# MoE expert-pair loop on TensorE: split into up and down phases with the next pair's gather issued inside the current down projection, b_down staging moved, and weight loads of one early pair made finer

A Trainium2 kernel in raw Bass, reviewed for correctness before it was run.

## The reference

~~~python
import jax, jax.numpy as jnp
from jax import lax
import numpy as np
D_MODEL = 1024
BATCH = 1
SEQ = 256
DEPTH = 1
CHUNK = 64
N_MEM = 256
EPS = 1e-6
ROPE_THETA = 10000.0
RET_HEADS = 4
RET_DK = 64
RET_DV = 128
SWA_HEADS = 4
SWA_KV_HEADS = 2
SWA_DH = 64
SWA_WINDOW = 128
SWA_WIN_CHUNKS = SWA_WINDOW // CHUNK
MEM_HEADS = 4
MEM_DH = 64
N_EXPERTS = 32
TOP_K = 4
D_EXPERT = D_MODEL
SWIGLU_LIMIT = 7.0
SWIGLU_ALPHA = 1.702
MOE_BLOCK = 256
RET_QK_W = RET_HEADS * RET_DK
RET_V_W = RET_HEADS * RET_DV
SWA_Q_W = SWA_HEADS * SWA_DH
SWA_KV_W = SWA_KV_HEADS * SWA_DH
MEM_Q_W = MEM_HEADS * MEM_DH
MEM_KV_W = 2 * MEM_HEADS * MEM_DH
MIX_WIDTH = RET_V_W + SWA_Q_W + MEM_Q_W
IN_SPLITS = (RET_QK_W, RET_QK_W, RET_V_W, RET_V_W, SWA_Q_W, SWA_KV_W, SWA_KV_W, MEM_Q_W)
IN_WIDTH = RET_QK_W * 2 + RET_V_W * 2 + SWA_Q_W + SWA_KV_W * 2 + MEM_Q_W
kernel_name = "hybrid_retention_swa_memory_moe_block"
def rms_norm(x, g):
    xf = x.astype(jnp.float32)
    y = xf * lax.rsqrt(jnp.mean(xf * xf, axis=-1, keepdims=True) + EPS)
    return (y * g.astype(jnp.float32)).astype(x.dtype)
def rope_tables(positions, dim):
    inv = ROPE_THETA ** (-jnp.arange(0, dim, 2, dtype=jnp.float32) / dim)
    ang = positions.astype(jnp.float32)[..., None] * inv
    return jnp.cos(ang), jnp.sin(ang)
def apply_rope(x, cos, sin):
    x1, x2 = jnp.split(x.astype(jnp.float32), 2, axis=-1)
    c = cos[:, :, None, :]
    s = sin[:, :, None, :]
    return jnp.concatenate([x1 * c - x2 * s, x2 * c + x1 * s], axis=-1).astype(x.dtype)
def retention(q, k, v, g, positions):
    B, S = q.shape[0], q.shape[1]
    nc = S // CHUNK
    f32 = jnp.float32
    cos, sin = rope_tables(positions, RET_DK)
    q = apply_rope(q, cos, sin).astype(f32)
    k = apply_rope(k, cos, sin).astype(f32) * (RET_DK ** -0.5)
    log_gamma = jnp.log1p(-(2.0 ** (-5.0 - jnp.arange(RET_HEADS, dtype=f32))))
    idx = jnp.arange(CHUNK, dtype=f32)
    intra = jnp.exp(log_gamma[:, None, None] * jnp.abs(idx[:, None] - idx[None, :]))
    q_dec = jnp.exp(log_gamma[:, None] * (idx + 1.0)[None, :]).T
    k_dec = jnp.exp(log_gamma[:, None] * (CHUNK - 1.0 - idx)[None, :]).T
    chunk_dec = jnp.exp(log_gamma * CHUNK)
    qc = q.reshape(B, nc, CHUNK, RET_HEADS, RET_DK)
    kc = k.reshape(B, nc, CHUNK, RET_HEADS, RET_DK)
    vc = v.astype(f32).reshape(B, nc, CHUNK, RET_HEADS, RET_DV)
    scores = jnp.einsum('bnihd,bnjhd->bnhij', qc, kc) * intra
    o_intra = jnp.einsum('bnhij,bnjhe->bnihe', scores, vc)
    kv = jnp.einsum('bnjhd,bnjhe->bnhde', kc * k_dec[None, None, :, :, None], vc)
    def step(state, kv_n):
        return state * chunk_dec[None, :, None, None] + kv_n, state
    _, prev = lax.scan(step, jnp.zeros((B, RET_HEADS, RET_DK, RET_DV), f32), jnp.moveaxis(kv, 1, 0))
    prev = jnp.moveaxis(prev, 0, 1)
    o_inter = jnp.einsum('bnihd,bnhde->bnihe', qc * q_dec[None, None, :, :, None], prev)
    o = (o_intra + o_inter).reshape(B, S, RET_HEADS, RET_DV)
    o = o * lax.rsqrt(jnp.mean(o * o, axis=-1, keepdims=True) + EPS)
    o = jax.nn.silu(g.astype(f32)) * o
    return o.reshape(B, S, RET_V_W).astype(v.dtype)
def sliding_window_attention(q, k, v, q_gain, k_gain, sinks, positions):
    B, S = q.shape[0], q.shape[1]
    nc = S // CHUNK
    grp = SWA_HEADS // SWA_KV_HEADS
    f32 = jnp.float32
    cos, sin = rope_tables(positions, SWA_DH)
    q = apply_rope(rms_norm(q, q_gain), cos, sin)
    k = apply_rope(rms_norm(k, k_gain), cos, sin)
    qc = q.astype(f32).reshape(B, nc, CHUNK, SWA_KV_HEADS, grp, SWA_DH)
    kc = k.astype(f32).reshape(B, nc, CHUNK, SWA_KV_HEADS, SWA_DH)
    vc = v.astype(f32).reshape(B, nc, CHUNK, SWA_KV_HEADS, SWA_DH)
    pad = SWA_WIN_CHUNKS - 1
    pw = ((0, 0), (pad, 0), (0, 0), (0, 0), (0, 0))
    kp = jnp.pad(kc, pw)
    vp = jnp.pad(vc, pw)
    kb = jnp.concatenate([kp[:, w:w + nc] for w in range(SWA_WIN_CHUNKS)], axis=2)
    vb = jnp.concatenate([vp[:, w:w + nc] for w in range(SWA_WIN_CHUNKS)], axis=2)
    logits = jnp.einsum('bnihgd,bnjhd->bnhgij', qc, kb) * (SWA_DH ** -0.5)
    key_chunk = (jnp.arange(nc)[:, None] - pad
                 + (jnp.arange(SWA_WIN_CHUNKS * CHUNK) // CHUNK)[None, :])
    valid = key_chunk >= 0
    logits = jnp.where(valid[None, :, None, None, None, :], logits, -jnp.inf)
    sink = sinks.astype(f32).reshape(SWA_KV_HEADS, grp)[None, None, :, :, None, None]
    m = jnp.maximum(jnp.max(logits, axis=-1, keepdims=True), sink)
    p = jnp.exp(logits - m)
    attn = p / (jnp.sum(p, axis=-1, keepdims=True) + jnp.exp(sink - m))
    o = jnp.einsum('bnhgij,bnjhd->bnihgd', attn, vb)
    return o.reshape(B, S, SWA_Q_W).astype(v.dtype)
def memory_attention(q, mk, mv, q_gain, k_gain):
    B, S = q.shape[0], q.shape[1]
    f32 = jnp.float32
    qn = rms_norm(q, q_gain).astype(f32)
    kn = rms_norm(mk, k_gain).astype(f32)
    logits = jnp.einsum('bshd,bmhd->bhsm', qn, kn) * (MEM_DH ** -0.5)
    attn = jax.nn.softmax(logits, axis=-1)
    o = jnp.einsum('bhsm,bmhd->bshd', attn, mv.astype(f32))
    return o.reshape(B, S, MEM_Q_W).astype(mv.dtype)
def moe_ffn(h, w_router, b_router, w_up, b_up, w_down, b_down):
    B, S, D = h.shape
    T = B * S
    TK = T * TOP_K
    ht = h.reshape(T, D)
    logits = (ht @ w_router + b_router).astype(jnp.float32)
    top_val, top_idx = lax.top_k(logits, TOP_K)
    gates = jax.nn.softmax(top_val, axis=-1)
    flat_e = top_idx.reshape(TK).astype(jnp.int32)
    flat_t = jnp.arange(TK, dtype=jnp.int32) // TOP_K
    flat_g = gates.reshape(TK)
    order = jnp.argsort(flat_e)
    se = flat_e[order]
    counts = jnp.zeros((N_EXPERTS,), jnp.int32).at[flat_e].add(1)
    starts = jnp.cumsum(counts) - counts
    padded = ((counts + MOE_BLOCK - 1) // MOE_BLOCK) * MOE_BLOCK
    pad_ends = jnp.cumsum(padded)
    pad_starts = pad_ends - padded
    dest = pad_starts[se] + (jnp.arange(TK, dtype=jnp.int32) - starts[se])
    n_rows = ((TK + MOE_BLOCK - 1) // MOE_BLOCK) * MOE_BLOCK + N_EXPERTS * MOE_BLOCK
    n_blocks = n_rows // MOE_BLOCK
    row_tok = jnp.full((n_rows,), T, jnp.int32).at[dest].set(flat_t[order])
    row_gate = jnp.zeros((n_rows,), jnp.float32).at[dest].set(flat_g[order])
    block_e = jnp.minimum(
        jnp.searchsorted(pad_ends, jnp.arange(n_blocks, dtype=jnp.int32) * MOE_BLOCK, side='right'),
        N_EXPERTS - 1).astype(jnp.int32)
    h_pad = jnp.concatenate([ht, jnp.zeros((1, D), ht.dtype)], axis=0)
    def expert_block(args):
        e, tok, gate = args
        xb = h_pad[tok]
        hu = xb @ w_up[e] + b_up[e]
        x_glu, x_lin = jnp.split(hu, 2, axis=-1)
        x_glu = jnp.minimum(x_glu, SWIGLU_LIMIT)
        x_lin = jnp.clip(x_lin, -SWIGLU_LIMIT, SWIGLU_LIMIT)
        act = x_glu * jax.nn.sigmoid(SWIGLU_ALPHA * x_glu) * (x_lin + 1.0)
        y = act @ w_down[e] + b_down[e]
        return y * gate[:, None].astype(y.dtype)
    y = lax.map(expert_block, (block_e, row_tok.reshape(n_blocks, MOE_BLOCK),
                               row_gate.reshape(n_blocks, MOE_BLOCK)))
    out = jax.ops.segment_sum(y.reshape(n_rows, D), row_tok, num_segments=T + 1)[:T]
    return out.reshape(B, S, D).astype(h.dtype)
def setup_inputs(seed: int = 0) -> dict:
    key = jax.random.key(seed)
    ks = jax.random.split(key, 24)
    f32 = jnp.float32
    nrm = lambda k, shape, s: jax.random.normal(k, shape, f32) * s
    gain = lambda k, shape: 1.0 + 0.02 * jax.random.normal(k, shape, f32)
    x = jax.random.normal(ks[0], (BATCH, SEQ, D_MODEL), f32)
    mem = jax.random.normal(ks[1], (BATCH, N_MEM, D_MODEL), f32)
    offsets = jax.random.randint(ks[2], (BATCH, 1), 0, 64, dtype=jnp.int32) * CHUNK
    positions = (offsets + jnp.arange(SEQ, dtype=jnp.int32)[None, :]).astype(jnp.int32)
    return {
        "x": x,
        "mem": mem,
        "positions": positions,
        "g_mix": gain(ks[3], (DEPTH, D_MODEL)),
        "g_mem": gain(ks[4], (DEPTH, D_MODEL)),
        "w_in": nrm(ks[5], (DEPTH, D_MODEL, IN_WIDTH), D_MODEL ** -0.5),
        "w_mem_kv": nrm(ks[6], (DEPTH, D_MODEL, MEM_KV_W), D_MODEL ** -0.5),
        "swa_q_gain": gain(ks[7], (DEPTH, SWA_DH)),
        "swa_k_gain": gain(ks[8], (DEPTH, SWA_DH)),
        "swa_sinks": nrm(ks[9], (DEPTH, SWA_HEADS), 0.5),
        "mem_q_gain": gain(ks[10], (DEPTH, MEM_DH)),
        "mem_k_gain": gain(ks[11], (DEPTH, MEM_DH)),
        "w_out": nrm(ks[12], (DEPTH, MIX_WIDTH, D_MODEL), MIX_WIDTH ** -0.5),
        "g_ffn": gain(ks[13], (DEPTH, D_MODEL)),
        "w_router": nrm(ks[14], (DEPTH, D_MODEL, N_EXPERTS), D_MODEL ** -0.5),
        "b_router": nrm(ks[15], (DEPTH, N_EXPERTS), 0.01),
        "w_up": nrm(ks[16], (DEPTH, N_EXPERTS, D_MODEL, 2 * D_EXPERT), D_MODEL ** -0.5),
        "b_up": nrm(ks[17], (DEPTH, N_EXPERTS, 2 * D_EXPERT), 0.01),
        "w_down": nrm(ks[18], (DEPTH, N_EXPERTS, D_EXPERT, D_MODEL), D_EXPERT ** -0.5),
        "b_down": nrm(ks[19], (DEPTH, N_EXPERTS, D_MODEL), 0.01),
    }
def reference(x, mem, positions, g_mix, g_mem, w_in, w_mem_kv, swa_q_gain, swa_k_gain, swa_sinks,
              mem_q_gain, mem_k_gain, w_out, g_ffn, w_router, b_router, w_up, b_up, w_down, b_down):
    B, S = x.shape[0], x.shape[1]
    split_at = []
    acc = 0
    for w in IN_SPLITS[:-1]:
        acc += w
        split_at.append(acc)
    for l in range(DEPTH):
        h = rms_norm(x, g_mix[l])
        proj = h @ w_in[l]
        rq, rk, rv, rg, sq, sk, sv, mq = jnp.split(proj, split_at, axis=-1)
        mkv = rms_norm(mem, g_mem[l]) @ w_mem_kv[l]
        mk, mv = jnp.split(mkv, 2, axis=-1)
        n_mem = mem.shape[1]
        o_ret = retention(rq.reshape(B, S, RET_HEADS, RET_DK), rk.reshape(B, S, RET_HEADS, RET_DK),
                          rv.reshape(B, S, RET_HEADS, RET_DV), rg.reshape(B, S, RET_HEADS, RET_DV),
                          positions)
        o_swa = sliding_window_attention(sq.reshape(B, S, SWA_HEADS, SWA_DH),
                                         sk.reshape(B, S, SWA_KV_HEADS, SWA_DH),
                                         sv.reshape(B, S, SWA_KV_HEADS, SWA_DH),
                                         swa_q_gain[l], swa_k_gain[l], swa_sinks[l], positions)
        o_mem = memory_attention(mq.reshape(B, S, MEM_HEADS, MEM_DH),
                                 mk.reshape(B, n_mem, MEM_HEADS, MEM_DH),
                                 mv.reshape(B, n_mem, MEM_HEADS, MEM_DH),
                                 mem_q_gain[l], mem_k_gain[l])
        x = x + jnp.concatenate([o_ret, o_swa, o_mem], axis=-1) @ w_out[l]
        x = x + moe_ffn(rms_norm(x, g_ffn[l]), w_router[l], b_router[l], w_up[l], b_up[l],
                        w_down[l], b_down[l])
    return x
_drawn_inputs = setup_inputs
def setup_inputs(seed=0):
    import zlib
    import numpy as np
    out = dict(_drawn_inputs(seed))
    spreads = {}
    factors = {'g_mem': 7.977,
     'swa_q_gain': 19.191,
     'swa_k_gain': 27.685,
     'swa_sinks': 8.0,
     'mem_q_gain': 6.196,
     'mem_k_gain': 5.577,
     'b_up': 36.727,
     'b_down': 42.49,
     'g_ffn': 4.505,
     'b_router': 7.242}
    for name, (base, spread) in spreads.items():
        noise = np.random.default_rng([zlib.crc32(name.encode()), seed]).standard_normal(out[name].shape)
        drawn = base * np.exp(spread * noise) if base else spread * noise
        out[name] = __import__('jax').numpy.asarray(drawn.astype(out[name].dtype))
    for name, factor in factors.items():
        out[name] = (out[name] * factor).astype(out[name].dtype)
    return out
~~~

## The kernel before

This version passed the check below.

Parts that the change does not touch are left out, as marked.

~~~python
from contextlib import ExitStack
import numpy as np
import concourse.bass as bass
from concourse import mybir
P = 128
CHUNK = 64
EPS = 1e-6
ROPE_THETA = 10000.0
RET_HEADS, RET_DV = 4, 128
SWA_HEADS, SWA_KV_HEADS = 4, 2
MEM_HEADS = 4
DH = 64
TOP_K = 4
LIMIT = 7.0
ALPHA = 1.702
SCALE = DH ** -0.5
MASKED = -1e30
FAR = 1e9
GONE = 3.0e38
SLOTS = 64
RING = 12
SLOT_COLS = 4096
# ... lines 23 to 25 left out
ALU = mybir.AluOpType
ACT = mybir.ActivationFunctionType
AX_X = mybir.AxisListType.X
TWO_PI_HI = 6.28125
TWO_PI_MID = float(np.float32(np.round((2 * np.pi - TWO_PI_HI) * 2.0 ** 20) / 2.0 ** 20))
TWO_PI_LO = float(np.float32(2 * np.pi - TWO_PI_HI - TWO_PI_MID))
ROUND = 12582912.0
PI = float(np.float32(np.pi)) - 2.0 ** -22
CONST_WIDTHS = {"ident": P, "iota": SLOTS, "half": 2, "row": 18, "before": P, "inv": DH // 2, "band": 6, "dist": 3 * P}
CONST_AT = {}
CONST_COLS = 0
# ... lines 37 to 39 left out
KEPT_CONSTS, EARLY_CONSTS = CONST_AT["row"][1], CONST_AT["before"][1]
ROW_WIDTHS = {"swa_q": DH, "swa_k": DH, "mem_q": DH, "mem_k": DH, "sinks": SWA_HEADS, "b_router": 32}
ROW_AT = {}
ROW_COLS = 0
# ... lines 44 to 71 left out
def layer_kernel(nc, x, mem, x_turned, mem_turned, positions, w_mq, w_in, w_mem_kv, small_params, w_out_rows, w_router, w_moe, b_up,
                 b_down, constants, out):
    _, S, D = x.shape
    E = w_router.shape[2]
    F = b_up.shape[2] // 2
    TILES = S // P
    KD = D // P
    KF = F // P
    PAIRS = E // 2
    BLOCKS = S // SLOTS
    N = 512
    MQ_BANKS = RV_BANKS = RET_O_BANKS = (2, 7)
    MIXED_BANKS = (0, 1, 3, 4)
    HEAD_BANKS = (5, 6, 0, 1)
    RET_BANKS = (2, 7, 3, 4)
    H2_BANKS, H2_LAST = (2, 7, 5, 6), 3
    ROUTE_BANKS = (2, 5)
    FIRST_GATHER_BANKS, GATHER_BANKS = (6, 7), (1, 3)
    DOWN_BANKS, TURN_BANKS, BACK_BANK = (0, 2), (0, 1), 2
    RESULT_BANKS = (4, 5, 6, 7)
    assert (S, D, F, E) == (256, 1024, 1024, P // 4) and mem.shape[1] == S
    MIX_CHUNKS = 8
    UP_CHUNKS = KD
    DOWN_CHUNKS = KF // 2
    PAIR_CHUNKS = UP_CHUNKS + DOWN_CHUNKS
    TWOS = PAIR_CHUNKS // 2
    assert RING == PAIR_CHUNKS
    FIRST_ORDER = (0, 1, 4, 5, 2, 3, 6, 7, 8, 9, 10, 11)
    SECOND_PIECES = {0: (0, 1, 2, 4), 1: (0, 2, 4), 4: (0, 2, 4), 5: (0, 2, 4)}
    SINGLES, LATE_SLOT = 10, 10
    TWO_LOADS = [int(sum(1 + (j == LATE_SLOT) + (len(SECOND_PIECES[j]) - 1 if j in SECOND_PIECES else 1 if j < SINGLES else 0.5)
                         for j in (2 * d, 2 * d + 1))) for d in range(TWOS)]
    FIRST_PIECES = (0, 1, 2, 4, 6, KD)
    GAIN_COLS = 3 * KD
    FILLING = 8
    with ExitStack() as ctx:
        def sb(name, shape, dt=F32):
            return ctx.enter_context(nc.sbuf_tensor(name, shape, dt))
        def sem(name):
            return ctx.enter_context(nc.semaphore(name))
        psum = ctx.enter_context(nc.psum_tensor("psum", [P, 8, N], F32))
# ... lines 113 to 227 left out
        swa_w_in = [sem(f"swa_w_in{i}") for i in range(len(FIRST_PIECES) - 1)]
        bup_in, bdown_in, out_written = sem("bup_in"), sem("bdown_in"), sem("out_written")
        w_mq_in, w_mem_in = sem("w_mq_in"), sem("w_mem_in")
        w_group_in, w_out_in = [sem(f"w_group_in{n}") for n in range(3)], [sem(f"w_out_in{n}") for n in range(2)]
# ... lines 232 to 235 left out
        half_used = sem("half_used")
        slot_used = sem("slot_used")
        dve_step, pool_step = sem("dve_step"), sem("pool_step")
        squares = {n: sem(f"squares_{n}") for n in ("mem", "x", "mk", "mq", "swa", "ret", "ffn")}
# ... lines 240 to 270 left out
        sel_ready, gated_ready, whose_ready = sem("sel_ready"), sem("gated_ready"), sem("whose_ready")
        biased, gathered, xt_ready = sem("biased"), sem("gathered"), sem("xt_ready")
        glu_ready, lin1_ready = sem("glu_ready"), sem("lin1_ready")
        sig_ready, act_ready = sem("sig_ready"), sem("act_ready")
        up_done = sem("up_done")
        up_read = sem("up_read")
        gatesT_ready, bdown_used = sem("gatesT_ready"), sem("bdown_used")
        gated_turned, back_ready = sem("gated_turned"), sem("back_ready")
        act_turned, actT_ready = sem("act_turned"), sem("actT_ready")
        y_half = sem("y_half")
        down_half, y_ready, combined, y_added = sem("down_half"), sem("y_ready"), sem("combined"), sem("y_added")
        def pair_used(q):
            return q * PAIR_CHUNKS + (MIX_CHUNKS + PAIR_CHUNKS)
        block = ctx.enter_context(nc.Block())
        def overflowing(eng):
            eng.wait_ge(count_ready, 1)
            return eng.value_load(count_i[0:1, 0:1], min_val=0, max_val=S) > SLOTS
        def further_blocks(eng, pair):
            with eng.Fori(0, BLOCKS - 1) as b:
                with eng.Fori(0, PAIRS) as p:
                    pair(b * PAIRS + p, p)
        def x_piece(i):
            return slice((KD - FIRST_PIECES[i + 1]) * S, (KD - FIRST_PIECES[i]) * S + (0 if i else GAIN_COLS))
        @block.sync
        def _(sp):
# ... lines 296 to 319 left out
            def first_chunk(j):
                sp.dma_start(slots[j], chunk(j)).then_inc(two_in[j // 2], 16)
            sp.wait_ge(slot_used, 3)
            for n in range(2):
                sp.dma_start(w_out[n], w_out_rows[n]).then_inc(w_out_in[n], 16)
            sp.wait_ge(squares["mem"], TILES)
            first_chunk(0)
            for j in range(1, 4):
                sp.wait_ge(slot_used, 3 + j)
                first_chunk(j)
            sp.wait_ge(memP_turned, MEM_HEADS)
# ... lines 331 to 338 left out
            first_chunk(8)
            sp.wait_ge(slot_used, MIX_CHUNKS - 1)
            first_chunk(9)
            for i, part in enumerate((slice(SLOT_COLS // 2, SLOT_COLS), slice(0, SLOT_COLS // 2))):
# ... lines 343 to 349 left out
            def wait_used(q, j):
                sp.wait_ge(slot_used, q * PAIR_CHUNKS + (MIX_CHUNKS - PAIR_CHUNKS + j + 1))
            def credit(d):
                for arrived in (odd_in[d],) if d < TWOS - 1 else (tenth_half_in, *quarters_in):
                    sp.sem_inc(arrived, 16)
            def second_pair():
# ... lines 356 to 369 left out
                for d in range(TWOS):
                    credit(d)
            def pair(q, p, single=0):
                for d in range(TWOS):
                    if d < single:
                        for i, done in enumerate((two_in[d], odd_in[d])):
                            wait_used(q, 2 * d + i)
# ... lines 377 to 381 left out
            def pair_before_last():
                q = PAIRS - 2
                for d in range(TWOS - 1):
                    wait_used(q, 2 * d + 1)
# ... lines 386 to 392 left out
            def last_pair():
                q = PAIRS - 1
                for j in range(PAIR_CHUNKS):
                    wait_used(q, j)
                    src = chunk(q * PAIR_CHUNKS + j)
                    if j == PAIR_CHUNKS - 2:
                        arrived = two_in[j // 2], tenth_half_in
                    elif j == PAIR_CHUNKS - 1:
                        arrived = quarters_in
                    else:
                        arrived = (odd_in if j % 2 else two_in)[j // 2],
                    size = SLOT_COLS // len(arrived)
                    for k, done in enumerate(arrived):
                        part = slice(k * size, (k + 1) * size)
                        sp.dma_start(slots[j][:, part], src[:, part]).then_inc(done, 16)
            def store_result():
                for n in range(2):
                    for t in range(TILES):
                        sp.wait_ge(y_added, 2 * n + t + 1)
                        sp.dma_start(out[0, t * P:(t + 1) * P, n * N:(n + 1) * N], xy[:, t, n * N:(n + 1) * N]
                                     ).then_inc(out_written, 16)
            second_pair()
            pair(2, 2, single=3)
            pair(3, 3, single=1)
            with sp.Fori(4, PAIRS - 2) as q:
                pair(q, q)
            pair_before_last()
            last_pair()
            with sp.If(overflowing(sp)):
                further_blocks(sp, lambda r, p: pair(r + PAIRS, p))
                store_result()
            with sp.Else():
                store_result()
            sp.wait_ge(out_written, 16 * 4)
        @block.gpsimd
        def _(pool):
            count = [0]
            def step(ins):
                count[0] += 1
# ... lines 432 to 457 left out
        def _(act):
# ... lines 459 to 563 left out
                spare = XT_cols[:, t * N:(t + 1) * N]
                nc.scalar.activation(spare, xy[:, t, n * N:(n + 1) * N], ACT.Square, accum_out=ss_half[:, c:c + 1]
                                     ).then_inc(squares["ffn"], 1)
            square_half(0)
            square_half(1)
            for t in range(TILES):
                square_half(2 + t)
                act.wait_ge(top_ready, t + 1)
                nc.scalar.activation(powers[:, t], logits[:, t], ACT.Exp, bias=top_neg[:, t:t + 1])
                nc.scalar.activation(top_g[:, t], top_v[:, t, 0:TOP_K], ACT.Exp, bias=top_neg[:, t:t + 1],
                                     accum_out=top_sum[:, t:t + 1]).then_inc(top_exp, 1)
            act.wait_ge(gates_turned, 1)
            nc.scalar.activation(gatesT[0:E], psum[0:E, 4, 0:256].rearrange("p (t n) -> p t n", t=TILES), ACT.Copy
                                 ).then_inc(gatesT_ready, 1)
            def pair(q, bdown=False):
                for i in range(2):
                    act.wait_ge(glu_ready, 2 * q + (i + 1))
                    nc.scalar.activation(sig, glu, ACT.Sigmoid, scale=ALPHA).then_inc(sig_ready, 1)
                    if i == 0:
                        act.wait_ge(gated_turned, q + 1)
                        nc.scalar.activation(back, psum[:, BACK_BANK, 0:256].rearrange("p (t n) -> p t n", t=TILES), ACT.Copy
                                             ).then_inc(back_ready, 1)
                    elif bdown:
                        act.wait_ge(act_ready, 2 * q + 2)
                        act.dma_start(Y[0:E, :], b_down[0]).then_inc(bdown_in, 16)
                    act.wait_ge(act_turned, 2 * q + (i + 1))
                    nc.scalar.activation(actT[:, 4 * i:4 * i + 4],
                                         psum[:, TURN_BANKS[i]].rearrange("p (k s) -> p k s", k=4), ACT.Copy
                                         ).then_inc(actT_ready, 1)
                for n in range(2):
                    if n == 0:
                        act.wait_ge(down_half, q + 1)
                        if bdown:
                            act.wait_ge(bdown_used, 1)
                    else:
                        act.wait_ge(slot_used, pair_used(q))
                    parts = ((0, N // 2, y_half), (N // 2, N, y_ready)) if n == 1 else ((0, N, y_ready),)
                    for lo, hi, ready in parts:
                        nc.scalar.activation(Y[:, n * N + lo:n * N + hi], psum[:, DOWN_BANKS[n], lo:hi], ACT.Copy
                                             ).then_inc(ready, 1)
            pair(0)
            pair(1, bdown=True)
            with act.Fori(2, PAIRS) as q:
                pair(q)
            with act.If(overflowing(act)):
                further_blocks(act, lambda r, p: pair(r + PAIRS))
        @block.vector
        def _(dve):
            V = nc.vector
# ... lines 613 to 831 left out
            def take_gathered(q, i, banks=GATHER_BANKS):
                dve.wait_ge(gathered, 2 * q + (i + 1))
                turned_gain(XT[:, 4 * i:4 * i + 4], psum[:, banks[i]], 2 * KD, 4 * i, 4, P).then_inc(xt_ready, 1)
            for b in range(BLOCKS):
                last = V.tensor_scalar(place[:, :, b * E:(b + 1) * E], spots, -1.0 - b * SLOTS, None, ALU.add)
# ... lines 837 to 839 left out
            turned_gain(XT[:, 0:2], psum[:, 6, 0:2 * P], 2 * KD, 0, 2, P).then_inc(xt_first, 1)
            turned_gain(XT[:, 2:4], psum[:, 6, 2 * P:4 * P], 2 * KD, 2, 2, P).then_inc(xt_ready, 1)
            dve.wait_ge(counted, 1)
            step(V.tensor_reduce(count_f, psum[:, 4, 256:256 + E], AX_X, ALU.max))
            V.tensor_copy(count_i, count_f[0:1]).then_inc(count_ready, 1)
            take_gathered(0, 1, FIRST_GATHER_BANKS)
            def pair(q, p, first=False):
                if not first:
                    for i in range(2):
                        take_gathered(q, i)
                build_sel(q + 1)
                if not first:
                    dve.wait_ge(back_ready, q)
                build_gated(q, p)
                for i in range(2):
                    dve.wait_ge(up_done, 4 * q + (2 * i + 1))
                    V.tensor_scalar(glu, psum[:, i], LIMIT, None, ALU.min).then_inc(glu_ready, 1)
                    dve.wait_ge(up_done, 4 * q + (2 * i + 2))
                    V.tensor_scalar(lin, psum[:, 2 + i], LIMIT, -LIMIT, ALU.min, ALU.max).then_inc(up_read, 1)
                    dve.wait_ge(up_read, 2 * q + (i + 1))
                    V.scalar_tensor_tensor(out=lin, in0=lin, scalar=1.0, in1=glu, op0=ALU.add, op1=ALU.mult
                                           ).then_inc(lin1_ready, 1)
                    dve.wait_ge(lin1_ready, 2 * q + (i + 1))
                    dve.wait_ge(sig_ready, 2 * q + (i + 1))
                    V.tensor_tensor(sig, lin, sig, ALU.mult).then_inc(act_ready, 1)
                    if i == 0:
                        dve.wait_ge(act_ready, 2 * q + 1)
                        dve.wait_ge(biased, q + 1)
                        build_whose(p + 1)
            def add_result(done):
                for c in range(4):
                    n, t = c // 2, c % 2
                    dve.wait_ge(combined, done - 3 + c)
                    part = xy[:, t, n * N:(n + 1) * N]
                    V.tensor_tensor(part, psum[:, RESULT_BANKS[c]], part, ALU.add).then_inc(y_added, 1)
            pair(0, 0, first=True)
            with dve.Fori(1, PAIRS) as q:
# ... lines 877 to 883 left out
        def _(pe):
# ... lines 885 to 913 left out
            def project(n, t, b, done, steps=range(KD), used=0):
                pe.wait_ge(w_group_in[n], 16)
                for k in steps:
                    mm = pe.matmul(psum[:, b], hT[:, k, t * P:(t + 1) * P], w_group_sb[n][:, k],
                                   start=k == 0, stop=k == KD - 1)
                    if used and k == steps[0]:
                        mm.then_inc(slot_used, used)
                if k == KD - 1:
                    mm.then_inc(done, 1)
# ... lines 923 to 934 left out
            pe.wait_ge(mv_ready, 2)
            turn_heads(lambda t, g: mk[:, t, g * P:(g + 1) * P], 5, 2, turnedA)
            turn_heads(lambda t, g: mq[:, t, g * P:(g + 1) * P], 6, 2, turnedA)
            pe.wait_ge(swa_qk_ready, 2)
            pe.wait_ge(sv_ready, 2)
            turn_heads(lambda t, g: sqk[:, t, g * P:(g + 1) * P], 0, 2, turnedA)
            turn_heads(lambda t, g: sqk[:, t, 256:384], 1, 1, turnedA)
            pe.wait_ge(mq_ready, 2)
            project(1, 1, RV_BANKS[1], rv_done, range(4))
            pe.wait_ge(turnsA_ready, 4)
            for g in range(MEM_HEADS // 2):
                for t in range(TILES):
                    for h in (2 * g, 2 * g + 1):
                        r = DH * (h % 2)
                        mm = pe.matmul(psum[:, HEAD_BANKS[h], t * 256:(t + 1) * 256], mqT[r:r + DH, g, t * P:(t + 1) * P],
                                       mkT[r:r + DH, g, :], start=True, stop=True)
                        if t == TILES - 1:
                            mm.then_inc(mem_scored, 1)
# ... lines 953 to 956 left out
            pe.wait_ge(rv_ready, 2)
            turn_heads(lambda t, g: rqk[:, t, g * P:(g + 1) * P], 2, 2, turnedB)
            turn_heads(lambda t, g: rqk[:, t, (2 + g) * P:(3 + g) * P], 7, 2, turnedB)
            pe.wait_ge(mem_exp, 2 * MEM_HEADS)
            for g in range(2):
                for t in range(TILES):
                    for h in (g, g + 2):
                        r = DH * (h // 2)
                        mm = pe.matmul(psum[:, HEAD_BANKS[h], t * P:(2 * t + 1) * P],
                                       sqT[r:r + DH, g, t * P:(t + 1) * P], skT[r:r + DH, 0:(t + 1) * P],
                                       start=True, stop=True)
                        if t == TILES - 1:
                            mm.then_inc(swa_scored, 1)
            project(2, 1, 4, rg_done)
            def score_ret(g):
                for b in range(2):
                    for h in (2 * g, 2 * g + 1):
                        r = DH * (h % 2)
                        if h == 3 and b == 0:
                            pe.wait_ge(rg_ready, 2)
                        mm = pe.matmul(psum[:, RET_BANKS[h], b * 256:256 + b * P], rkT[r:r + DH, g, b * P:(b + 1) * P],
                                       rqT[r:r + DH, g, b * P:2 * P], start=True, stop=True)
                        if b == 1:
                            mm.then_inc(ret_scored, 1)
                        elif h == 0:
                            mm.then_inc(slot_used, 1)
            pe.wait_ge(turnsB_ready, 2)
            pe.wait_ge(rg_ready, 1)
# ... lines 985 to 994 left out
            for g in range(2):
                pe.wait_ge(retP_ready, 2 * g + 2)
                for h in (2 * g, 2 * g + 1):
                    mm = pe.matmul(psum[:, RET_O_BANKS[0], h * P:(h + 1) * P], retP[:, h, 0:P], rv[:, 0, h * P:(h + 1) * P],
                                   start=True, stop=True)
                if g == 1:
                    mm.then_inc(ret_read, 1)
                for h in (2 * g, 2 * g + 1):
                    pe.matmul(psum[:, RET_O_BANKS[1], h * P:(h + 1) * P], retP[:, h, P:2 * P], rv[:, 0, h * P:(h + 1) * P],
                              start=True, stop=False)
                    mm = pe.matmul(psum[:, RET_O_BANKS[1], h * P:(h + 1) * P], retP[:, h, 2 * P:3 * P],
                                   rv[:, 1, h * P:(h + 1) * P], start=False, stop=True)
            mm.then_inc(ret_read, 1)
            for g in range(2):
# ... lines 1009 to 1021 left out
            for g in range(2):
                pe.wait_ge(swaPT_ready, 2 * g + 2)
                for c, (t, b) in enumerate(((0, 0), (1, 0), (1, 1))):
                    for r in range(2):
                        h = 2 * g + r
                        first = g * 256 + t * P
                        mm = pe.matmul(psum[r * DH:(r + 1) * DH, 4, first:first + P], sv[:, b, g * DH:(g + 1) * DH],
                                       swaPT[:, h, c * P:(c + 1) * P], start=b == 0, stop=b == t)
            mm.then_inc(swa_read, 1)
            def mix(c, steps):
                n, t = c // 2, c % 2
                for i in steps:
                    k = (6, 7, 4, 5, 0, 1, 2, 3)[i]
                    if i == 4 and n == 0:
                        pe.wait_ge(cat_ret, t + 1)
                    mm = pe.matmul(psum[:, MIXED_BANKS[c]], catT[:, k, t * P:(t + 1) * P],
                                   w_out_sb[n][:, k], start=i == 0, stop=i == KD - 1)
                    if c == 3 and i == KD // 2 - 1:
                        mm.then_inc(half_used, 1)
                if i == KD - 1:
                    mm.then_inc(mixed, 1)
            def turn_h2(c):
# ... lines 1044 to 1048 left out
                for k in range(4):
                    first = (4 * i + k) * P
                    bank, col = (H2_LAST, k - 2) if c == 3 and k >= 2 else (H2_BANKS[c], k)
                    if c == 3 and k == 2:
                        pe.wait_ge(x2_ready, c + 1)
                    mm = turn(psum[:, bank, col * P:(col + 1) * P], xy[:, t, first:first + P])
                    if k == 0 and c in (1, 3):
                        mm.then_inc(slot_used, 1)
                    elif c == 3 and k == 1:
                        mm.then_inc(h2_half, 1)
                mm.then_inc(h2_turned, 1)
            def route(t, steps=range(KD)):
                for k in steps:
                    if t == 1 and k == 4:
                        pe.wait_ge(h2T_half, 1)
                    elif k % 4 == 0 or (t == 1 and k == 6):
                        pe.wait_ge(h2T_ready, 2 * (k // 4) + t + 1)
                    mm = pe.matmul(psum[:, ROUTE_BANKS[t], 0:E], hT[:, k, t * P:(t + 1) * P], wr[:, k],
# ... lines 1067 to 1069 left out
            def count(t):
                pe.wait_ge(chosen_ready, t + 1)
                here = psum[:, ROUTE_BANKS[t], 64:64 + E]
                mm = pe.matmul(here, before, chosen[:, t], start=True, stop=t == 0)
                if t == 1:
                    mm = pe.matmul(here, ones, chosen[:, 0], start=False, stop=True)
                mm.then_inc(placed, 1)
            pe.wait_ge(swaPT_ready, 4)
# ... lines 1078 to 1098 left out
            route(0)
            mix(3, range(5, 7))
            count(0)
            mix(3, range(7, 8))
            route(1, range(2))
            turn_h2(3)
            route(1, range(2, KD))
            def bias(p, banks, start=False):
                for n in banks:
                    rows = slice(n * E, (n + 1) * E)
                    mm = pe.matmul(psum[:, n], whose[rows, :], bup_rows[rows, :], start=start, stop=False,
                                   skip_group_check=True)
                return mm
            def gather(q, ks=range(KD), banks=GATHER_BANKS):
                pe.wait_ge(sel_ready, q + 1)
                for k in ks:
                    c = (k % 4) * P
                    for t in range(TILES):
                        mm = pe.matmul(psum[:, banks[k // 4], c:c + P], xy[:, t, k * P:(k + 1) * P], sel[:, t],
                                       start=t == 0, stop=t == TILES - 1)
                    if k % 4 == 3:
                        mm.then_inc(gathered, 1)
            def gather_first(t, ks):
                pe.wait_ge((sel_first, sel_ready)[t], 1)
                for k in ks:
                    c = (k % 4) * P
                    mm = pe.matmul(psum[:, FIRST_GATHER_BANKS[k // 4], c:c + P], xy[:, t, k * P:(k + 1) * P], sel[:, t],
                                   start=t == 0 and k == ks[0], stop=t == 1, skip_group_check=True)
                if t == 1:
                    mm.then_inc(gathered, 1)
            gather_first(0, range(KD // 2))
            count(1)
            pe.wait_ge(bup_in, 16 * 4)
            pe.wait_ge(whose_ready, 1)
            bias(0, (0, 2), start=True)
            gather_first(1, range(KD // 2))
            pe.matmul(psum[:, 4, 256:256 + E], ones, chosen[:, 0], start=True, stop=False)
            pe.matmul(psum[:, 4, 256:256 + E], ones, chosen[:, 1], start=False, stop=True).then_inc(counted, 1)
            def turn_gates():
                pe.wait_ge(count_ready, 1)
                pe.wait_ge(gates_ready, TILES)
                for t in range(TILES):
                    mm = turn(psum[0:E, 4, t * P:(t + 1) * P], gates[:, t])
                mm.then_inc(gates_turned, 1)
            def combine(q, cs=range(4), start=False):
                pe.wait_ge(back_ready, q + 1)
                for c in cs:
                    n, t = c // 2, c % 2
                    pe.wait_ge(y_ready, 2 * q + (n + 1))
                    pe.matmul(psum[:, RESULT_BANKS[c]], back[:, t], Y[:, n * N:(n + 1) * N], start=start, stop=False,
                              skip_group_check=True).then_inc(combined, 1)
            def combine_bdown(cs):
                pe.wait_ge(gatesT_ready, 1)
                pe.wait_ge(bdown_in, 16)
                for c in cs:
                    n, t = c // 2, c % 2
                    mm = pe.matmul(psum[:, RESULT_BANKS[c]], gatesT[0:E, t], Y[0:E, n * N:(n + 1) * N], start=False, stop=False,
                                   skip_group_check=True)
                if c == 3:
                    mm.then_inc(bdown_used, 1)
            def turn_act(q, i):
                pe.wait_ge(act_ready, 2 * q + (i + 1))
                for k in range(4):
                    mm = turn(psum[:, TURN_BANKS[i], k * P:(k + 1) * P], sig[:, k * P:(k + 1) * P])
                mm.then_inc(act_turned, 1)
            def wait_chunk(q, j, first):
                if first:
                    if j % 2 == 0:
                        pe.wait_ge(two_in[j // 2], 48 if j == LATE_SLOT else 32)
                elif j % 2 == 0:
                    pe.wait_ge(two_in[j // 2], q * 16 + 16 * (TWO_LOADS[j // 2] - 1))
                elif j < PAIR_CHUNKS - 1:
                    pe.wait_ge(odd_in[j // 2], q * 16)
            def pair(q, p, first=False, second=False, own=False):
                half = UP_CHUNKS // 2
                order = FIRST_ORDER[:UP_CHUNKS] if first else range(UP_CHUNKS)
                for place, j in enumerate(order):
                    if first and j == 0:
                        pe.wait_ge(xt_first, 1)
                    elif not first and j == 0:
                        pe.wait_ge(up_read, 2 * q)
                        gather(q, range(KD // 2))
                        pe.wait_ge(y_ready, 2 * q)
                        pe.wait_ge(xt_ready, 2 * q + 1)
                    elif first and j == 1:
                        pe.wait_ge(xt_ready, 1)
                    elif j == 1:
                        gather(q, range(KD // 2, KD))
                        if not own:
                            combine(q - 1, (2,), start=second)
                    elif j == 2:
                        if not first and not own:
                            combine(q - 1, (3,), start=second)
                        pe.wait_ge(xt_ready, 2 * q + 2)
                    if j == half - 1 and not first:
                        pe.wait_ge(whose_ready, q + 1)
                        bias(p, (0, 2))
                    elif j == (UP_CHUNKS - 1 if first else half + 1):
                        bias(p, (1, 3)).then_inc(biased, 1)
                    if j == (UP_CHUNKS - 1 if first else half + 2):
                        pe.wait_ge(gated_ready, q + 1)
                        pe.wait_ge(up_read, 2 * q + 1)
                        turn(psum[:, BACK_BANK, 0:P], gated[:, 0])
                        turn(psum[:, BACK_BANK, P:2 * P], gated[:, 1]).then_inc(gated_turned, 1)
                    if j == UP_CHUNKS - 1:
                        turn_act(q, 0)
                    wait_chunk(q, j, first)
                    weights = [slots[j][:, k * 2 * F:(k + 1) * 2 * F] for k in range(2)]
                    last = j % half == half - 1
                    for i in range(2):
                        k = 2 * (j % half) + i
                        for part in range(2):
                            bank = j // half + 2 * part
                            for e in range(2):
                                r = e * SLOTS
                                column = (2 * part + e) * N
                                mm = pe.matmul(psum[r:r + SLOTS, bank], XT[:, k, r:r + SLOTS],
                                               weights[i][:, column:column + N],
                                               start=k == 0 and not (first and j < half),
                                               stop=k == KD - 1, skip_group_check=True)
                                if place > 0 and order[place - 1] == half - 1 and i + part + e == 0:
                                    mm.then_inc(slot_used, 1)
                            if first and j == 0 and i + part == 0:
                                mm.then_inc(half_used, 1)
                            if last and i == 1:
                                mm.then_inc(up_done, 1)
                        if first and i == 0 and j in SECOND_PIECES:
                            mm.then_inc(half_used, 1)
                        if first and i == 0 and j == half + 1:
                            gather_first(0, range(KD // 2, KD))
                            gather_first(1, range(KD // 2, KD))
                        elif first and i == 0 and j == 2:
                            turn_gates()
                    if not last:
                        mm.then_inc(slot_used, 1)
                pe.wait_ge(back_ready, q + 1)
                for i in range(DOWN_CHUNKS):
                    if i == 1:
                        turn_act(q, 1)
                    if i % 2 == 0:
                        pe.wait_ge(actT_ready, 2 * q + (i // 2 + 1))
                    last = i == DOWN_CHUNKS - 1
                    slot = slots[UP_CHUNKS + i]
                    wait_chunk(q, UP_CHUNKS + i, first)
                    for n in range(2):
                        if not first and i == DOWN_CHUNKS - 2 and n == 1:
                            pe.wait_ge(tenth_half_in, q * 16)
                        for k in range(2):
                            if last and (n, k) == (1, 1):
                                combine(q, (0, 1), start=first)
                            if last and not first:
                                pe.wait_ge(quarters_in[2 * n + k], q * 16)
                            for e in range(2):
                                r = e * SLOTS
                                column = ((2 * n + k) * 2 + e) * N
                                mm = pe.matmul(psum[r:r + SLOTS, DOWN_BANKS[n]], actT[:, 2 * i + k, r:r + SLOTS],
                                               slot[:, column:column + N],
                                               start=i == 0 and k == 0, stop=last and k == 1)
                                if i + k + n + e == 0:
                                    mm.then_inc(slot_used, 1)
                            if last and k == 1 and n == 0:
                                mm.then_inc(down_half, 1)
                    mm.then_inc(slot_used, 1)
                    if second and i == DOWN_CHUNKS - 2:
                        combine_bdown(range(4))
                if own:
                    combine(q, (2, 3))
            pair(0, 0, first=True)
            pair(1, 1, second=True)
            overflow = overflowing(pe)
            with pe.Fori(2, PAIRS) as q:
                pair(q, q)
            pe.wait_ge(y_half, PAIRS)
            pe.matmul(psum[:, RESULT_BANKS[2], 0:N // 2], back[:, 0], Y[:, N:N + N // 2], start=False, stop=False,
                      skip_group_check=True)
            pe.wait_ge(y_ready, 2 * PAIRS)
            pe.matmul(psum[:, RESULT_BANKS[2], N // 2:N], back[:, 0], Y[:, N + N // 2:2 * N], start=False, stop=False,
                      skip_group_check=True).then_inc(combined, 1)
            combine(PAIRS - 1, (3,))
            with pe.If(overflow):
                further_blocks(pe, lambda r, p: pair(r + PAIRS, p, own=True))
def by_rows(w):
    k, n = w.shape[0] // P, w.shape[1]
    return w.reshape(k, P, n).transpose(1, 0, 2).reshape(P, k * n)
def up_chunks(w):
    e, d, n = w.shape
    w = w.reshape(e // 2, 2, d // (2 * P), 2, P, 2, 2, n // 4).transpose(0, 6, 2, 4, 3, 5, 1, 7)
    return w.reshape(e // 2, d // P, P, 2 * n)
def down_chunks(w):
    e, f, n = w.shape
    w = w.reshape(e // 2, 2, f // (2 * P), 2, P, 2, n // 2).transpose(0, 2, 4, 5, 3, 1, 6)
    return w.reshape(e // 2, f // (2 * P), P, 4 * n)
def in_order(up, down):
    chunks = np.concatenate([up, down], 1)
    a, j, r, c = chunks.shape
    return chunks.reshape(a * j // 2, 2, r, c).transpose(0, 2, 1, 3).reshape(a * j // 2, r, 2 * c)
def turned_rows(x):
    n, d = x.shape
    return x.reshape(n, d // P, P).transpose(2, 1, 0)
def kernel(**inputs):
    import concourse.bacc as bacc
    from concourse.bass_utils import run_bass_kernel_spmd
    nc = bacc.Bacc("TRN2", target_bir_lowering=False, num_devices=1, dynamic_dma_scratch_size=1024)
    a = {name: np.asarray(value) for name, value in inputs.items()}
    gains = [a[name].reshape(-1, P) for name in ("g_mix", "g_mem", "g_ffn")]
    w_in = a["w_in"][0]
    params = [a[name] for name in ("swa_q_gain", "swa_k_gain", "mem_q_gain", "mem_k_gain", "swa_sinks", "b_router")]
    arrays = {
# ... lines 1307 to 1312 left out
        "w_router": a["w_router"], "w_moe": in_order(up_chunks(a["w_up"][0]), down_chunks(a["w_down"][0])), "b_up": a["b_up"],
        "b_down": a["b_down"],
        "constants": shape_constants(a["w_router"].shape[2]),
    }
    arrays = {name: np.ascontiguousarray(value) for name, value in arrays.items()}
    args = [nc.dram_tensor(f"in_{name}", a.shape, mybir.dt.from_np(a.dtype), kind="ExternalInput").ap()
            for name, a in arrays.items()]
    out = nc.dram_tensor("out_0", arrays["x"].shape, F32, kind="ExternalOutput").ap()
# ... lines 1321 to 1324 left out
~~~

## The change

The tensor engine's per-pair routine is split into `up`, `down` and `gather`, so that the token gather for pair q runs between the first two and the last two down chunks of pair q-1. The vector engine can then turn the gathered tokens into `XT` while the tensor engine still has down-projection work. The `b_down` rows are staged in `actT_cols`, which is idle during the second pair's up projection, and are added there instead of from `Y` in the down phase. The sync engine also loads the first six chunks of pair 3 one by one, so they arrive sooner.

~~~diff
--- before.py
+++ after.py
@@ -412,9 +412,9 @@
                         sp.dma_start(out[0, t * P:(t + 1) * P, n * N:(n + 1) * N], xy[:, t, n * N:(n + 1) * N]
                                      ).then_inc(out_written, 16)
             second_pair()
             pair(2, 2, single=3)
-            pair(3, 3, single=1)
+            pair(3, 3, single=3)
             with sp.Fori(4, PAIRS - 2) as q:
                 pair(q, q)
             pair_before_last()
             last_pair()
@@ -575,27 +575,27 @@
             act.wait_ge(gates_turned, 1)
             nc.scalar.activation(gatesT[0:E], psum[0:E, 4, 0:256].rearrange("p (t n) -> p t n", t=TILES), ACT.Copy
                                  ).then_inc(gatesT_ready, 1)
             def pair(q, bdown=False):
+                if bdown:
+                    act.wait_ge(slot_used, pair_used(q - 1))
+                    act.dma_start(actT_cols[0:E, :], b_down[0]).then_inc(bdown_in, 16)
                 for i in range(2):
                     act.wait_ge(glu_ready, 2 * q + (i + 1))
                     nc.scalar.activation(sig, glu, ACT.Sigmoid, scale=ALPHA).then_inc(sig_ready, 1)
                     if i == 0:
                         act.wait_ge(gated_turned, q + 1)
                         nc.scalar.activation(back, psum[:, BACK_BANK, 0:256].rearrange("p (t n) -> p t n", t=TILES), ACT.Copy
                                              ).then_inc(back_ready, 1)
-                    elif bdown:
-                        act.wait_ge(act_ready, 2 * q + 2)
-                        act.dma_start(Y[0:E, :], b_down[0]).then_inc(bdown_in, 16)
+                    if bdown and i == 0:
+                        act.wait_ge(bdown_used, 1)
                     act.wait_ge(act_turned, 2 * q + (i + 1))
                     nc.scalar.activation(actT[:, 4 * i:4 * i + 4],
                                          psum[:, TURN_BANKS[i]].rearrange("p (k s) -> p k s", k=4), ACT.Copy
                                          ).then_inc(actT_ready, 1)
                 for n in range(2):
                     if n == 0:
                         act.wait_ge(down_half, q + 1)
-                        if bdown:
-                            act.wait_ge(bdown_used, 1)
                     else:
                         act.wait_ge(slot_used, pair_used(q))
                     parts = ((0, N // 2, y_half), (N // 2, N, y_ready)) if n == 1 else ((0, N, y_ready),)
                     for lo, hi, ready in parts:
@@ -1110,8 +1110,10 @@
                                    skip_group_check=True)
                 return mm
             def gather(q, ks=range(KD), banks=GATHER_BANKS):
                 pe.wait_ge(sel_ready, q + 1)
+                pe.wait_ge(up_read, 2 * q)
+                pe.wait_ge(actT_ready, 2 * q)
                 for k in ks:
                     c = (k % 4) * P
                     for t in range(TILES):
                         mm = pe.matmul(psum[:, banks[k // 4], c:c + P], xy[:, t, k * P:(k + 1) * P], sel[:, t],
@@ -1146,17 +1148,16 @@
                     n, t = c // 2, c % 2
                     pe.wait_ge(y_ready, 2 * q + (n + 1))
                     pe.matmul(psum[:, RESULT_BANKS[c]], back[:, t], Y[:, n * N:(n + 1) * N], start=start, stop=False,
                               skip_group_check=True).then_inc(combined, 1)
-            def combine_bdown(cs):
+            def combine_bdown():
                 pe.wait_ge(gatesT_ready, 1)
                 pe.wait_ge(bdown_in, 16)
-                for c in cs:
+                for c in range(4):
                     n, t = c // 2, c % 2
-                    mm = pe.matmul(psum[:, RESULT_BANKS[c]], gatesT[0:E, t], Y[0:E, n * N:(n + 1) * N], start=False, stop=False,
+                    mm = pe.matmul(psum[:, RESULT_BANKS[c]], gatesT[0:E, t], actT_cols[0:E, n * N:(n + 1) * N], start=False, stop=False,
                                    skip_group_check=True)
-                if c == 3:
-                    mm.then_inc(bdown_used, 1)
+                mm.then_inc(bdown_used, 1)
             def turn_act(q, i):
                 pe.wait_ge(act_ready, 2 * q + (i + 1))
                 for k in range(4):
                     mm = turn(psum[:, TURN_BANKS[i], k * P:(k + 1) * P], sig[:, k * P:(k + 1) * P])
@@ -1168,25 +1169,21 @@
                 elif j % 2 == 0:
                     pe.wait_ge(two_in[j // 2], q * 16 + 16 * (TWO_LOADS[j // 2] - 1))
                 elif j < PAIR_CHUNKS - 1:
                     pe.wait_ge(odd_in[j // 2], q * 16)
-            def pair(q, p, first=False, second=False, own=False):
+            def up(q, p, first=False, second=False, own=False):
                 half = UP_CHUNKS // 2
                 order = FIRST_ORDER[:UP_CHUNKS] if first else range(UP_CHUNKS)
                 for place, j in enumerate(order):
                     if first and j == 0:
                         pe.wait_ge(xt_first, 1)
-                    elif not first and j == 0:
-                        pe.wait_ge(up_read, 2 * q)
-                        gather(q, range(KD // 2))
+                    elif first and j == 1:
+                        pe.wait_ge(xt_ready, 1)
+                    elif j == 0:
                         pe.wait_ge(y_ready, 2 * q)
                         pe.wait_ge(xt_ready, 2 * q + 1)
-                    elif first and j == 1:
-                        pe.wait_ge(xt_ready, 1)
-                    elif j == 1:
-                        gather(q, range(KD // 2, KD))
-                        if not own:
-                            combine(q - 1, (2,), start=second)
+                    elif j == 1 and not own:
+                        combine(q - 1, (2,), start=second)
                     elif j == 2:
                         if not first and not own:
                             combine(q - 1, (3,), start=second)
                         pe.wait_ge(xt_ready, 2 * q + 2)
@@ -1199,8 +1196,10 @@
                         pe.wait_ge(gated_ready, q + 1)
                         pe.wait_ge(up_read, 2 * q + 1)
                         turn(psum[:, BACK_BANK, 0:P], gated[:, 0])
                         turn(psum[:, BACK_BANK, P:2 * P], gated[:, 1]).then_inc(gated_turned, 1)
+                    if j == half + 2 and second:
+                        combine_bdown()
                     if j == UP_CHUNKS - 1:
                         turn_act(q, 0)
                     wait_chunk(q, j, first)
                     weights = [slots[j][:, k * 2 * F:(k + 1) * 2 * F] for k in range(2)]
@@ -1230,10 +1229,10 @@
                         elif first and i == 0 and j == 2:
                             turn_gates()
                     if not last:
                         mm.then_inc(slot_used, 1)
-                pe.wait_ge(back_ready, q + 1)
-                for i in range(DOWN_CHUNKS):
+            def down(q, chunks, first=False):
+                for i in chunks:
                     if i == 1:
                         turn_act(q, 1)
                     if i % 2 == 0:
                         pe.wait_ge(actT_ready, 2 * q + (i // 2 + 1))
@@ -1258,26 +1257,36 @@
                                     mm.then_inc(slot_used, 1)
                             if last and k == 1 and n == 0:
                                 mm.then_inc(down_half, 1)
                     mm.then_inc(slot_used, 1)
-                    if second and i == DOWN_CHUNKS - 2:
-                        combine_bdown(range(4))
-                if own:
-                    combine(q, (2, 3))
-            pair(0, 0, first=True)
-            pair(1, 1, second=True)
+            def own_pair(q, p):
+                gather(q)
+                up(q, p, own=True)
+                down(q, range(DOWN_CHUNKS))
+                combine(q, (2, 3))
+            first_chunks, last_chunks = range(2), range(2, DOWN_CHUNKS)
+            up(0, 0, first=True)
+            down(0, first_chunks, first=True)
+            gather(1)
+            down(0, last_chunks, first=True)
+            up(1, 1, second=True)
+            down(1, first_chunks)
             overflow = overflowing(pe)
             with pe.Fori(2, PAIRS) as q:
-                pair(q, q)
+                gather(q)
+                down(q - 1, last_chunks)
+                up(q, q)
+                down(q, first_chunks)
+            down(PAIRS - 1, last_chunks)
             pe.wait_ge(y_half, PAIRS)
             pe.matmul(psum[:, RESULT_BANKS[2], 0:N // 2], back[:, 0], Y[:, N:N + N // 2], start=False, stop=False,
                       skip_group_check=True)
             pe.wait_ge(y_ready, 2 * PAIRS)
             pe.matmul(psum[:, RESULT_BANKS[2], N // 2:N], back[:, 0], Y[:, N + N // 2:2 * N], start=False, stop=False,
                       skip_group_check=True).then_inc(combined, 1)
             combine(PAIRS - 1, (3,))
             with pe.If(overflow):
-                further_blocks(pe, lambda r, p: pair(r + PAIRS, p, own=True))
+                further_blocks(pe, lambda r, p: own_pair(r + PAIRS, p))
 def by_rows(w):
     k, n = w.shape[0] // P, w.shape[1]
     return w.reshape(k, P, n).transpose(1, 0, 2).reshape(P, k * n)
 def up_chunks(w):
~~~

## The check

The check is the build for the chip, then a run in the instruction-level simulator with its race detector on. The run must end, and the outputs must be finite and agree with the reference within bounds. The ways it can end:

A. it passes
B. a data race: two accesses to the same memory (SBUF, PSUM or DRAM) that nothing orders, a PSUM bank conflict among them
C. a semaphore race: a wait that different increments can meet, or an increment or clear that is not ordered with a wait and can change what the wait sees
D. deadlock or hang: instructions wait on each other for ever, whether the build finds the cycle, the simulator stops, or the run times out
E. NaN or inf turns up in an output or on the way
F. wrong values: finite, but they differ from the reference by more than the check allows
G. a read of memory that was never written or still holds another tile's data, or an access out of bounds
H. the build refuses the kernel: no space, an operand or instruction that the hardware rules do not allow, or a check of the builder such as low-precision accumulation
I. the chip stops the program with an error

## The review, before the run

**Gather banks (1, 3), moved earlier.** In pair q-1, bank 1 holds the second glu half and then `turn_act(q-1, 1)`; bank 3 holds the second lin half.
- `pe.wait_ge(up_read, 2 * q)` covers both DVE reads.
- The new `pe.wait_ge(actT_ready, 2 * q)` covers ACT's copy out of bank 1.
- `turn_act(q-1, 1)` is issued at down chunk 1, before `gather(q)`, so ACT can reach 2q. There is no cycle.
- Down chunks 2 and 3 write banks 0 and 2 while DVE reads 1 and 3.
- The next write to 1 and 3 is up chunk 4, after `xt_ready, 2 * q + 2` at j == 2.

**XT and sel.** `gathered` for pair q follows every matmul of `up(q-1)` in PE order, so DVE may overwrite `XT`. `build_sel(q)` runs in DVE pair q-1 and gives `sel_ready` q+1. `build_sel(q+1)` follows both `take_gathered` waits. For q=1 the needs are `sel_ready` 2, `up_read` 2 and `actT_ready` 2, all reached from `up(0)` and chunks 0 and 1 of `down(0)`.

**Removed `back_ready` wait before down.** Down chunk 0 overwrites bank 2, which ACT copies into `back`. It still waits for `actT_ready` 2q+1. ACT issues that copy after the `back` copy, so its increment implies the bank 2 read is over. The old code already relied on this order: `y_ready` alone covers the `y_half` copy. `combine` keeps its own `back_ready` wait.

**Banks 0 and 2 across pairs.** `up(q)` still waits for `y_ready, 2 * q` before chunk 0. The down group now spans the loop edge: opened before the loop, closed at the top of the body, reopened at the bottom, closed after it. Trace order and run order agree. Gather's `start` clears only banks 1 and 3.

**b_down in actT.**
- ACT waits for `slot_used` 20 (8 mix chunks + 12), the last down matmul of pair 0, so PE no longer reads `actT`.
- PE waits for `bdown_in` 16, then reads at j == 6, after combines 2 and 3 at j = 1, 2 have started banks 6 and 7. Banks 4 and 5 were started in `down(0)`.
- ACT waits for `bdown_used` before its first `actT` write of pair 1. Before that wait it has issued `sig` and `back`, which PE and DVE need to get on. PE needs nothing later from ACT to reach `combine_bdown`, so there is no deadlock.
- Width is 8 × 128 = 1024, which matches b_down's 1024 columns. The fp32 weights multiply `actT`, so its dtype should suit a plain DMA.

**Y.** The old wait on `act_ready` before the DMA into `Y` suggests `glu` and `lin` share its bytes. That still works: combines 2 and 3 of pair q-1 precede `up_done` 4q+1, and Y is written only after `down_half`.

**Counts.** Chunk order on PE is unchanged, so each pair still gives 12 `slot_used`, 2 `gathered`, 2 `actT_ready` and 4 `combined`. `down(q - 1, ...)` passes the right index to `quarters_in` and `tenth_half_in`. `first=True` reaches both halves of `down(0)`, so `start=first` and the 48/32 waits hold.

**SP.** `single=3` is the form pair 2 already uses. A single load adds 16 to `odd_in` by DMA where a double one credits 16. The credit at q=4 follows `wait_used`, which follows PE's wait for 48. Single then double passed before for d=0.

**Overflow path.** `own_pair` gathers, runs up and down, then combines 2 and 3. Its j == 1 case falls through harmlessly and j == 2 still waits for `xt_ready`.

**Numerics.** The fp32 order of the b_down addition does not change: in each result bank it still comes between pair 0's combine and pair 1's.

**Least trust.** The staging in `actT_cols`, whose definition is not shown. If another live buffer such as `sig` were a view of it, the DMA would race with ACT's sigmoid of pair 1. Nothing visible says so.

A 77%, B 10%, C 2%, D 4%, E 1%, F 2%, G 1%, H 3%, I 0%.
Forecast: A.

## The result

The version passed the check. It also gave the right result on a Trainium2 chip.

## An earlier try

An earlier version of this change failed with a data race:

~~~text
PsumBankConflict: PSUM bank conflict (core 0): Activation READ(psum) and the earlier PE WRITE(psum) both use PSUM bank 1, partitions 0-31, and nothing orders them: the earlier instruction is PE instruction #401 and engine Activation is only synchronized with PE instructions through #391. Two engines may not access one 2048-byte PSUM bank within the same 32-partition quadrant at the same time, reads included and whether or not their bytes overlap (here partitions 0-127 on PE and 0-127 on Activation): the bank is one single-ported RAM per partition and the hardware does not arbitrate. On trn2 the NEFF runs to completion and NRT reports TRAINIUM_NC_ERROR_TYPE_PSUM_COLLISION (NRT_EXEC_COMPLETED_WITH_ERR, code 1004), a colliding read can return corrupted data and a colliding Activation or DVE write is mostly dropped; measured for every pairing of a PE write, an Activation read or write and a DVE read or write in one block, clean across quadrants and across banks. Order the two with a semaphore wait, or put them on different banks. (neuron-cc's scheduler fences such pairs, in a pass concourse does not run; Tile serializes the accesses to each PSUM bank.)
[cut]
~~~

From that version to this one:

~~~diff
--- before.py
+++ after.py
@@ -1106,18 +1106,19 @@
             def bias(p, banks, start=False):
                 for n in banks:
                     rows = slice(n * E, (n + 1) * E)
                     mm = pe.matmul(psum[:, n], whose[rows, :], bup_rows[rows, :], start=start, stop=False,
                                    skip_group_check=True)
                 return mm
             def gather(q, ks=range(KD), banks=GATHER_BANKS):
                 pe.wait_ge(sel_ready, q + 1)
                 pe.wait_ge(up_read, 2 * q)
+                pe.wait_ge(actT_ready, 2 * q)
                 for k in ks:
                     c = (k % 4) * P
                     for t in range(TILES):
                         mm = pe.matmul(psum[:, banks[k // 4], c:c + P], xy[:, t, k * P:(k + 1) * P], sel[:, t],
                                        start=t == 0, stop=t == TILES - 1)
                     if k % 4 == 3:
                         mm.then_inc(gathered, 1)
             def gather_first(t, ks):
                 pe.wait_ge((sel_first, sel_ready)[t], 1)
~~~

## Which parts matter

Each of these was run through the same check:

- the change without its part at lines 586 to 597 (from `elif bdown:`) of the kernel before: failed with a data race ("RaceCondition: Single-core race (core 0) / WRITE(everything) without proper synchronization with prior op WRITE(everything) that updates bdown_in to 32, but this WRITE only waited on bdown_in >= 16. The prior op is SDMA packets on HWDGE queue of Activation (qActDynamicHW) engines 0,1,2,3,4,5,6,7,8,9,10,11,12,13,14,15 (#6 on engine 0). / Prior Instruction I-673 : ACT DMACopy wait:S[act_ready]>=4 out=[dt.float32@everything_set+55474:[[57048, 32], [1, 1024]]] in=[dt.float32@in_b_down_set:[[1024, 32], [1, 1024]]] queue=qActDynamicHW mode=Copy oob_is_err=True")

## Why

The main hazard was PSUM bank 1. In pair q-1 it receives `turn_act(q-1, 1)`, which ACT copies into `actT`. It then receives the first half of `gather(q)`, because `GATHER_BANKS` is `(1, 3)`.

In the version before the change, `gather(q)` ran in the up phase of pair q, after all of pair q-1's down chunks. Down chunk 2 waits for `actT_ready, 2*q + (i // 2 + 1)`. For pair q-1 that value is 2(q-1) + 2 = 2q, so ACT had finished with bank 1 before any gather matmul was issued.

The change issues the gather between chunks 1 and 2, ahead of that wait. The line `pe.wait_ge(actT_ready, 2 * q)` in `gather` restores the same threshold. The earlier try lacked only this line and failed with the bank conflict on bank 1, an ACT read against a PE write. That pair of runs settles the point. The line cannot close a cycle, since `turn_act(q-1, 1)` is issued at chunk 1, before the gather, and ACT needs nothing later from PE to make that copy.

Bank 3 and the glu read of bank 1 belong to DVE. `pe.wait_ge(up_read, 2 * q)` covers both, because DVE increments `up_read` with the `lin` read, after the `glu` read. No run left this line out.

The down accumulation now stays open in banks 0 and 2 while the gather starts groups in banks 1 and 3. The Trainium skill's PSUM page says that a starting matmul clears written-bits only in its own bank, so the partial sums survive. A gather bank equal to 0 or 2 would have destroyed them (not run).

Chunk 0 of the down phase overwrites bank 2 without the old `back_ready` wait. ACT issues the `back` copy before the `actT` copy of i = 0, so `actT_ready` at 2q+1 implies that the read of bank 2 is over. The detector accepted this.

The `b_down` staging is a closed chain:
- ACT waits for `slot_used` 8 + 12 = 20, the end of pair 0's down phase, then issues the DMA.
- PE waits for `bdown_in` 16 and reads `actT_cols`.
- ACT waits for `bdown_used` before its first copy into `actT` in pair 1.

ACT had already waited for 20 at the end of `pair(0)`, through `pair_used(q)` with q = 0. The new `slot_used` wait therefore adds no order; it only states it.

`combine_bdown` runs at j == 6, after the combines at j == 1 and j == 2 have started banks 6 and 7. Banks 4 and 5 were started in `down(0, last_chunks, first=True)`. Placed before those combines, its sums in banks 6 and 7 would be overwritten by their `start` (not run).

The run that kept the old ACT lines shows that removing the old DMA is part of the change. Both DMAs then increment `bdown_in`, to 32 in all, while PE waits for 16. The old DMA itself waits for `act_ready` 2·1 + 2 = 4, so it comes later than the new one. `bdown_used` then no longer covers the write into `Y`, and the detector reported the race there.

That run also kept the old place of the `bdown_used` wait. It therefore does not show by itself that the wait before the `actT` copy is needed, and no run isolates it. Nor does any run isolate `single=3` for pair 3, whose counts rest partly on lines left out.

## On a chip

A simulator pass exercises one timing, and waits that are implied by ACT's issue order, such as the bank 2 read before chunk 0, depend on the hardware finishing in that order. The Trainium skill's PSUM page says that ScalarE's queue is strict FIFO and that a collision on the chip ends in error 1004 or wrong data rather than a stall. The chip run here gave the right result, but nothing shown says how many timings it covered.

## The review in hindsight

The forecast was right. The deciding step was "The new `pe.wait_ge(actT_ready, 2 * q)` covers ACT's copy out of bank 1", with the note that `turn_act` precedes the gather, so there is no cycle. The earlier try confirms that this line was needed.

The review did not say where the order had come from before: down chunk 2's `actT_ready` wait, which the gather had been moved ahead of. Naming it would have shown why the new line is essential.

It gave least trust to `actT_cols` as a possible view of a live buffer. The pass under the race detector closes that. The run with the old ACT lines kept did fail in the staging, but through two DMAs on `bdown_in`, not through an overlap of `actT_cols` with another live buffer.

Its step on the `slot_used` 20 wait was right; it did not add that ACT had already made that wait in `pair(0)`. Its statement that the credit at q=4 follows `wait_used` leans on lines left out.

## What to carry to other kernels

When a block of work is moved earlier in an engine's stream, list every wait it used to stand behind, including waits made by neighbouring code for other reasons, and restore those that guarded its PSUM banks or buffers. Here the lost order was a wait inside down chunk 2, and without it nothing ordered the gather against an ACT read of bank 1. When a DMA is moved, make sure the old one is gone: two DMAs on one semaphore let a wait for 16 pass without covering both.
